# Order of the jobs in the projection pipelines that end the recurrent and attention branches: the transpose of the branch output relative to the gate projections

A Trainium2 kernel in raw Bass, reviewed for correctness before it was run.

## The reference

~~~python
import math
import jax, jax.numpy as jnp
from jax import lax
import numpy as np
D_MODEL = 1024
BATCH = 1
SEQ = 128
DEPTH = 2
DEC_BATCH = 1
DEC_SEQ = 512
PAST_LEN = 128
GRID_W = 64
ATT_HEADS = 8
ATT_QK_DIM = 64
ATT_V_DIM = 2 * ATT_QK_DIM
ATT_QK_WIDTH = ATT_HEADS * 2 * ATT_QK_DIM
ATT_WIDTH = ATT_HEADS * ATT_V_DIM
ROPE_BASE = 10000.0
ROPE_AXIS_DIM = ATT_QK_DIM // 2
Q_BLOCK = 128
CONV_WIDTH = D_MODEL
CONV_K = 3
REC_HEADS = 8
REC_DK = 128
REC_DV = D_MODEL // REC_HEADS
REC_KW = REC_HEADS * REC_DK
REC_WIDTH = REC_HEADS * REC_DV
REC_CHUNK = 32
N_BRANCH = 3
PEER_HEADS = 8
PEER_N_KEYS = 128
PEER_N_EXPERTS = PEER_N_KEYS * PEER_N_KEYS
PEER_KEY_DIM = 256
PEER_HALF = PEER_KEY_DIM // 2
PEER_TOPK = 16
PEER_BLOCK = 128
LN_EPS = 1e-5
DEEPNORM_ALPHA = (2 * DEPTH) ** 0.25
DEEPNORM_BETA = (8 * DEPTH) ** -0.25
IN_SIZES = (ATT_QK_WIDTH, ATT_QK_WIDTH, ATT_WIDTH,
            CONV_WIDTH, CONV_WIDTH, CONV_WIDTH,
            REC_KW, REC_KW, REC_KW, REC_WIDTH, REC_WIDTH,
            N_BRANCH * D_MODEL)
W_IN_COLS = sum(IN_SIZES)
kernel_name = 'hybrid_diffusion_trunk_step'
def layer_norm(x, g, b):
    xf = x.astype(jnp.float32)
    mu = jnp.mean(xf, axis=-1, keepdims=True)
    var = jnp.mean(jnp.square(xf - mu), axis=-1, keepdims=True)
    return ((xf - mu) * lax.rsqrt(var + LN_EPS) * g.astype(jnp.float32) + b.astype(jnp.float32)).astype(x.dtype)
def rms_norm(x, g):
    xf = x.astype(jnp.float32)
    y = xf * lax.rsqrt(jnp.mean(jnp.square(xf), axis=-1, keepdims=True) + LN_EPS)
    return (y * g.astype(jnp.float32)).astype(x.dtype)
def split_cols(z):
    outs, start = [], 0
    for n in IN_SIZES:
        outs.append(z[..., start:start + n])
        start += n
    return outs
def rope_axial(x):
    T = x.shape[1]
    n_rows = T // GRID_W
    rows = jnp.repeat(jnp.arange(n_rows), GRID_W)
    cols = jnp.tile(jnp.arange(GRID_W), n_rows)
    freqs = ROPE_BASE ** (-jnp.arange(0, ROPE_AXIS_DIM, 2, dtype=jnp.float32) / ROPE_AXIS_DIM)
    def rot(xa, pos):
        ang = pos.astype(jnp.float32)[:, None] * freqs[None, :]
        cos, sin = jnp.cos(ang)[None, :, None, :], jnp.sin(ang)[None, :, None, :]
        xa = xa.astype(jnp.float32)
        x1, x2 = xa[..., :ROPE_AXIS_DIM // 2], xa[..., ROPE_AXIS_DIM // 2:]
        return jnp.concatenate([x1 * cos - x2 * sin, x1 * sin + x2 * cos], axis=-1)
    out = jnp.concatenate([rot(x[..., :ROPE_AXIS_DIM], rows), rot(x[..., ROPE_AXIS_DIM:], cols)], axis=-1)
    return out.astype(x.dtype)
def diff_attention(q1, q2, k1, k2, v, lam):
    B, T, H, dq = q1.shape
    nb = T // Q_BLOCK
    scale = dq ** -0.5
    def blocks(a):
        return a.reshape(B, nb, Q_BLOCK, H, dq).transpose(1, 0, 2, 3, 4)
    def one(qs):
        a1, a2 = qs
        s1 = jnp.einsum('bqhd,bkhd->bhqk', a1, k1).astype(jnp.float32) * scale
        s2 = jnp.einsum('bqhd,bkhd->bhqk', a2, k2).astype(jnp.float32) * scale
        pmap = jax.nn.softmax(s1, axis=-1) - lam * jax.nn.softmax(s2, axis=-1)
        return jnp.einsum('bhqk,bkhv->bqhv', pmap.astype(v.dtype), v)
    o = lax.map(one, (blocks(q1), blocks(q2)))
    return o.transpose(1, 0, 2, 3, 4).reshape(B, T, H, v.shape[-1])
def short_conv(u, w, b):
    up = jnp.pad(u, ((0, 0), (1, 1), (0, 0)))
    return up[:, :-2] * w[0] + up[:, 1:-1] * w[1] + up[:, 2:] * w[2] + b
def forget_log(fx, lb, shape):
    f = lb + (1.0 - lb) * jax.nn.sigmoid(fx.astype(jnp.float32))
    return jnp.log(f).reshape(shape)
def hgrn2_scan(q, logf, inp, s0):
    B, T, H, DK = q.shape
    DV = inp.shape[-1]
    n = T // REC_CHUNK
    def chunks(a):
        return a.astype(jnp.float32).reshape(B, n, REC_CHUNK, H, a.shape[-1]).transpose(1, 0, 3, 2, 4)
    k = -jnp.expm1(logf)
    mask = jnp.tril(jnp.ones((REC_CHUNK, REC_CHUNK), dtype=bool))
    def step(S, xs):
        qc, lc, kc, ic = xs
        b = jnp.cumsum(lc, axis=2)
        rel = jnp.where(mask[:, :, None], b[:, :, :, None, :] - b[:, :, None, :, :], -jnp.inf)
        A = jnp.einsum('bhtk,bhtsk,bhsk->bhts', qc, jnp.exp(rel), kc)
        o = jnp.einsum('bhts,bhsv->bhtv', A, ic) + jnp.einsum('bhtk,bhkv->bhtv', qc * jnp.exp(b), S)
        bl = b[:, :, -1:, :]
        S = jnp.exp(bl[:, :, 0, :])[..., None] * S + jnp.einsum('bhsk,bhsv->bhkv', kc * jnp.exp(bl - b), ic)
        return S, o
    S, o = lax.scan(step, s0.astype(jnp.float32), (chunks(q), chunks(logf), chunks(k), chunks(inp)))
    o = o.transpose(1, 0, 3, 2, 4).reshape(B, T, H, DV)
    return o, S
def token_mixer(h, l, p, ctx):
    B, T, _ = h.shape
    zq, zk, zv, zb, zc, zx, rq, rff, rfb, ri, rg, zg = split_cols(h @ p['w_in'])
    q = zq.reshape(B, T, ATT_HEADS, 2, ATT_QK_DIM)
    q1, q2 = q[..., 0, :], q[..., 1, :]
    k = zk.reshape(B, T, ATT_HEADS, 2 * ATT_QK_DIM)
    v = zv.reshape(B, T, ATT_HEADS, ATT_V_DIM)
    lam_init = 0.8 - 0.6 * math.exp(-0.3 * l)
    lp = p['attn_lambda'].astype(jnp.float32)
    lam = jnp.exp(jnp.sum(lp[0] * lp[1])) - jnp.exp(jnp.sum(lp[2] * lp[3])) + lam_init
    q_r = jax.nn.silu(rq).reshape(B, T, REC_HEADS, REC_DK)
    i_r = ri.reshape(B, T, REC_HEADS, REC_DV)
    logf_f = forget_log(rff, p['lb'][0], (B, T, REC_HEADS, REC_DK))
    logf_b = forget_log(rfb, p['lb'][1], (B, T, REC_HEADS, REC_DK))
    if ctx is None:
        k1, k2, vals = k[..., :ATT_QK_DIM], k[..., ATT_QK_DIM:], v
        s0 = jnp.zeros((B, 2, REC_HEADS, REC_DK, REC_DV), jnp.float32)
    else:
        k_ctx, v_ctx, s_ctx = ctx
        k_ctx = k_ctx.astype(k.dtype)
        q1, q2 = rope_axial(q1), rope_axial(q2)
        k1 = jnp.concatenate([rope_axial(k[..., :ATT_QK_DIM]), k_ctx[..., :ATT_QK_DIM]], axis=1)
        k2 = jnp.concatenate([rope_axial(k[..., ATT_QK_DIM:]), k_ctx[..., ATT_QK_DIM:]], axis=1)
        vals = jnp.concatenate([v, v_ctx.astype(v.dtype)], axis=1)
        s0 = s_ctx
    o_att = diff_attention(q1, q2, k1, k2, vals, lam)
    o_att = (rms_norm(o_att, p['attn_subln']) * (1.0 - lam_init)).reshape(B, T, ATT_WIDTH).astype(h.dtype)
    o_conv = zb * short_conv(zc * zx, p['conv_w'], p['conv_b'])
    o_f, s_f = hgrn2_scan(q_r, logf_f, i_r, s0[:, 0])
    o_b, s_b = hgrn2_scan(q_r[:, ::-1], logf_b[:, ::-1], i_r[:, ::-1], s0[:, 1])
    g_r = jax.nn.silu(rg.reshape(B, T, REC_HEADS, REC_DV).astype(jnp.float32))
    o_rec = (rms_norm(o_f + o_b[:, ::-1], p['rec_norm']) * g_r).reshape(B, T, REC_WIDTH).astype(h.dtype)
    gates = jax.nn.sigmoid(zg.reshape(B, T, N_BRANCH, D_MODEL))
    wb = p['w_branch']
    merged = (gates[..., 0, :] * (o_att @ wb[0]) + gates[..., 1, :] * (o_conv @ wb[1])
              + gates[..., 2, :] * (o_rec @ wb[2]))
    out = merged @ p['w_out']
    new_ctx = (k, v, jnp.stack([s_f, s_b], axis=1)) if ctx is None else None
    return out, new_ctx
def peer(h, wq, keys, u_tab, v_tab):
    B, T, D = h.shape
    nb = (B * T) // PEER_BLOCK
    def one(xb):
        q = (xb @ wq).reshape(PEER_BLOCK, PEER_HEADS, 2, PEER_HALF)
        s = jnp.einsum('thpd,hpnd->thpn', q, keys).astype(jnp.float32)
        s_top, i_top = lax.top_k(s, PEER_TOPK)
        cand = s_top[:, :, 0, :, None] + s_top[:, :, 1, None, :]
        cand_idx = i_top[:, :, 0, :, None] * PEER_N_KEYS + i_top[:, :, 1, None, :]
        best, pos = lax.top_k(cand.reshape(PEER_BLOCK, PEER_HEADS, PEER_TOPK * PEER_TOPK), PEER_TOPK)
        idx = jnp.take_along_axis(cand_idx.reshape(PEER_BLOCK, PEER_HEADS, PEER_TOPK * PEER_TOPK), pos, axis=-1)
        g = jax.nn.softmax(best, axis=-1)
        ue = jnp.take(u_tab, idx, axis=0)
        ve = jnp.take(v_tab, idx, axis=0)
        act = jax.nn.gelu(jnp.einsum('td,thkd->thk', xb, ue).astype(jnp.float32), approximate=False)
        return jnp.einsum('thk,thkd->td', (g * act).astype(ve.dtype), ve)
    y = lax.map(one, h.reshape(nb, PEER_BLOCK, D))
    return y.reshape(B, T, D)
def trunk_layer(x, mod, l, p, ctx):
    sh_a, sc_a, g_a, sh_f, sc_f, g_f = jnp.split(mod.astype(x.dtype), 6, axis=-1)
    h = x * (1.0 + sc_a) + sh_a
    mix, new_ctx = token_mixer(h, l, p, ctx)
    x = layer_norm(DEEPNORM_ALPHA * x + g_a * mix, p['ln_g'][0], p['ln_b'][0])
    h = x * (1.0 + sc_f) + sh_f
    ff = peer(h, p['peer_wq'], p['peer_keys'], p['peer_u'], p['peer_v'])
    x = layer_norm(DEEPNORM_ALPHA * x + g_f * ff, p['ln_g'][1], p['ln_b'][1])
    return x, new_ctx
def setup_inputs(seed: int = 0) -> dict:
    key = jax.random.key(seed)
    ks = jax.random.split(key, 24)
    def nrm(k, shape, s):
        return jax.random.normal(k, shape, jnp.float32) * s
    d_inv = D_MODEL ** -0.5
    return {
        'x_prompt': nrm(ks[0], (BATCH, SEQ, D_MODEL), 1.0),
        'x_sample': nrm(ks[1], (DEC_BATCH, DEC_SEQ, D_MODEL), 1.0),
        'c': nrm(ks[2], (DEC_BATCH, D_MODEL), 1.0),
        'cache_attn_k': nrm(ks[3], (DEC_BATCH, DEPTH, PAST_LEN, ATT_HEADS, 2 * ATT_QK_DIM), 1.0),
        'cache_attn_v': nrm(ks[4], (DEC_BATCH, DEPTH, PAST_LEN, ATT_HEADS, ATT_V_DIM), 1.0),
        'state_hgrn': nrm(ks[5], (DEC_BATCH, DEPTH, 2, REC_HEADS, REC_DK, REC_DV), 0.3),
        'c_ctx': nrm(ks[6], (D_MODEL,), 1.0),
        'mod_w': nrm(ks[7], (DEPTH, D_MODEL, 6 * D_MODEL), 0.5 * d_inv),
        'mod_b': nrm(ks[8], (DEPTH, 6 * D_MODEL), 0.01),
        'w_in': nrm(ks[9], (DEPTH, D_MODEL, W_IN_COLS), d_inv),
        'attn_lambda': nrm(ks[10], (DEPTH, 4, ATT_QK_DIM), 0.1),
        'attn_subln': 1.0 + nrm(ks[11], (DEPTH, ATT_V_DIM), 0.02),
        'conv_w': nrm(ks[12], (DEPTH, CONV_K, CONV_WIDTH), 0.5),
        'conv_b': nrm(ks[13], (DEPTH, CONV_WIDTH), 0.01),
        'rec_lb': nrm(ks[14], (DEPTH, 2, REC_KW), 1.0),
        'rec_norm': 1.0 + nrm(ks[15], (DEPTH, REC_DV), 0.02),
        'w_branch': nrm(ks[16], (DEPTH, N_BRANCH, D_MODEL, D_MODEL), d_inv),
        'w_out': nrm(ks[17], (DEPTH, D_MODEL, D_MODEL), DEEPNORM_BETA * d_inv),
        'ln_g': 1.0 + nrm(ks[18], (DEPTH, 2, D_MODEL), 0.02),
        'ln_b': nrm(ks[19], (DEPTH, 2, D_MODEL), 0.01),
        'peer_wq': nrm(ks[20], (DEPTH, D_MODEL, PEER_HEADS * PEER_KEY_DIM), d_inv),
        'peer_keys': nrm(ks[21], (DEPTH, PEER_HEADS, 2, PEER_N_KEYS, PEER_HALF), PEER_HALF ** -0.5),
        'peer_u': nrm(ks[22], (DEPTH, PEER_N_EXPERTS, D_MODEL), d_inv),
        'peer_v': nrm(ks[23], (DEPTH, PEER_N_EXPERTS, D_MODEL), DEEPNORM_BETA),
    }
def reference(x_prompt, x_sample, c, cache_attn_k, cache_attn_v, state_hgrn, c_ctx,
              mod_w, mod_b, w_in, attn_lambda, attn_subln, conv_w, conv_b, rec_lb, rec_norm,
              w_branch, w_out, ln_g, ln_b, peer_wq, peer_keys, peer_u, peer_v):
    lb_all = jnp.cumsum(jax.nn.softmax(rec_lb.astype(jnp.float32), axis=0), axis=0)
    lb_all = lb_all - lb_all[:1]
    y_p, y_s = x_prompt, x_sample
    ks, vs, ss = [], [], []
    for l in range(DEPTH):
        p = {'w_in': w_in[l], 'attn_lambda': attn_lambda[l], 'attn_subln': attn_subln[l],
             'conv_w': conv_w[l], 'conv_b': conv_b[l], 'lb': lb_all[l], 'rec_norm': rec_norm[l],
             'w_branch': w_branch[l], 'w_out': w_out[l], 'ln_g': ln_g[l], 'ln_b': ln_b[l],
             'peer_wq': peer_wq[l], 'peer_keys': peer_keys[l], 'peer_u': peer_u[l], 'peer_v': peer_v[l]}
        m_ctx = (jax.nn.silu(c_ctx) @ mod_w[l] + mod_b[l])[None, None, :]
        y_p, (k_l, v_l, s_l) = trunk_layer(y_p, m_ctx, l, p, None)
        ks.append(k_l)
        vs.append(v_l)
        ss.append(s_l)
        m_lat = (jax.nn.silu(c) @ mod_w[l] + mod_b[l])[:, None, :]
        y_s, _ = trunk_layer(y_s, m_lat, l, p, (cache_attn_k[:, l], cache_attn_v[:, l], state_hgrn[:, l]))
    new_cache_attn_k = jnp.stack(ks, axis=1)
    new_cache_attn_v = jnp.stack(vs, axis=1)
    new_state_hgrn = jnp.stack(ss, axis=1)
    return (y_p, y_s, new_cache_attn_k, new_cache_attn_v, new_state_hgrn)
_drawn_inputs = setup_inputs
def setup_inputs(seed=0):
    import zlib
    import numpy as np
    out = dict(_drawn_inputs(seed))
    spreads = {}
    factors = {'cache_attn_k': 4.561,
     'cache_attn_v': 4.187,
     'state_hgrn': 8.0,
     'mod_b': 3.001,
     'attn_lambda': 8.0,
     'attn_subln': 31.162,
     'conv_b': 39.366,
     'rec_norm': 36.265}
    for name, (base, spread) in spreads.items():
        noise = np.random.default_rng([zlib.crc32(name.encode()), seed]).standard_normal(out[name].shape)
        drawn = base * np.exp(spread * noise) if base else spread * noise
        out[name] = __import__('jax').numpy.asarray(drawn.astype(out[name].dtype))
    for name, factor in factors.items():
        out[name] = (out[name] * factor).astype(out[name].dtype)
    return out
~~~

## The kernel before

This version passed the check below.

Parts that the change does not touch are left out, as marked.

~~~python
import math
from contextlib import ExitStack, contextmanager
import numpy as np
import concourse.bass as bass
from concourse import mybir
F32 = mybir.dt.float32
F32R = mybir.dt.float32r
U32 = mybir.dt.uint32
ALU = mybir.AluOpType
ACT = mybir.ActivationFunctionType
AX = mybir.AxisListType
P = 128
D = 1024
KT = D // P
DEPTH = 2
LAT = 512
CTX = 128
TOK = LAT + CTX
NB = TOK // P
CHUNK = 512
HALF = CHUNK // 2
HEADS = 8
QK = 64
SCALE = QK ** -0.5
LEVELS = 7
EXPERTS = 128 * 128
PH = 8
TOPK = 16
EPS = 1e-5
ALPHA = (2 * DEPTH) ** 0.25
LOWEST = -3.0e38
TINY = 2.0 ** -63
GRID_W = 64
PAD = TOK + 4
LAM_INIT = [0.8 - 0.6 * math.exp(-0.3 * l) for l in range(DEPTH)]
ZQ, ZK, ZV, ZB, ZC, ZX, RQ, RFF, RFB, RI, RG, ZG = 0, 2, 4, 6, 8, 10, 12, 14, 16, 18, 20, 22
# ... lines 37 to 46 left out
def stage(nc, *names):
    with ExitStack() as ctx:
        sems = [ctx.enter_context(nc.semaphore(n)) for n in names]
# ... lines 50 to 83 left out
def projections(nc, name, jobs, ring, beside=None):
    beside = beside or Beside()
    weighted = [job for job in jobs if isinstance(job, Job)]
    runs = [(job, e) for job in jobs for e in ((0, 1) if isinstance(job, Job) else (None,))]
    half_of, n_halves = {}, 0
    for r, (job, e) in enumerate(runs):
# ... lines 90 to 94 left out
    PIECES = 2
    with ExitStack() as ctx:
        psum = [ctx.enter_context(nc.psum_tensor(f"{name}_ps{i}", [P, 1024], F32)) for i in range(4)]
        w_high = [ctx.enter_context(nc.sbuf_tensor(f"{name}_wh{i}", [P, KT, HALF], F32R)) for i in range(2)]
        w_low = [ctx.enter_context(nc.sbuf_tensor(f"{name}_wl{i}", [P, KT, HALF], F32R)) for i in range(2)]
        with stage(nc, f"{name}_w0", f"{name}_w1", f"{name}_tile", f"{name}_free0", f"{name}_free1",
                   f"{name}_free2", f"{name}_free3", f"{name}_dve", f"{name}_act", f"{name}_high", f"{name}_low",
                   f"{name}_pool", f"{name}_turned",
                   *[f"{name}_first{i}" for i in range(PIECES)], *[f"{name}_{n}" for n in beside.names]) as (block, sems):
            w_loaded, tile_done, slot_free = sems[0:2], sems[2], sems[3:7]
            dve_steps, act_steps, high_done, low_done, pool_steps, turn_high = sems[7:13]
            first_loaded, beside.S = sems[13:13 + PIECES], sems[13 + PIECES:]
            beside.tile_done, beside.low_done, beside.split_of = tile_done, low_done, lambda c: PIECES + 2 * c + 1
            def all_empty(eng, r):
                n = done_through[r]
                for j in range(min(4, n)):
                    eng.wait_ge(slot_free[j], (n - j + 3) // 4)
            def through(job):
                r = max(q for q in range(len(runs)) if runs[q][0] is job)
                return r, done_through[r]
            beside.all_empty, beside.through = all_empty, through
            def pieces(i):
                n = KT // PIECES if i == 0 else KT
# ... lines 118 to 121 left out
            def _(sp):
# ... lines 123 to 125 left out
                sp.dma_start(ring[0][:, :, HALF:], first[:, :, HALF:]).then_inc(w_loaded[0], 16)
                beside.load(sp)
                for c, job in enumerate(weighted[1:], 1):
                    if c >= 2:
                        sp.wait_ge(low_done, splits(2 * (c - 2) + 1))
                    sp.dma_start(ring[c % 2][:], job.weights).then_inc(w_loaded[c % 2], 16)
                beside.finish(sp)
            @block.tensor
            def _(pe):
                for t, (r, m) in enumerate(tiles):
                    job, ps = runs[r][0], psum[t % 4]
                    if isinstance(job, Turn):
                        pe.wait_ge(slot_free[t % 4], t // 4)
                        pe.wait_ge(beside.ready, m + 1)
                        for k in range(KT):
                            last = nc.tensor.transpose(ps[:, k * P:(k + 1) * P], job.rows[:, m, k * P:(k + 1) * P], job.ident[:])
# ... lines 142 to 183 left out
            def _(act):
# ... lines 185 to 194 left out
                for r, (job, e) in enumerate(runs):
# ... lines 196 to 201 left out
                    for t, m in tiles_of(r):
                        if job.engine == "scalar":
                            act.wait_ge(tile_done, t + 1)
                            empty(act, job, e, t, m, steps).then_inc(slot_free[t % 4], 1)
                    beside.scalar_after_half(act, half_of[r])
                    if half_of[r] + 2 < n_halves:
                        act.wait_ge(tile_done, done_through[r])
                        split(half_of[r] + 2)
            @block.vector
            def _(dve):
# ... lines 212 to 217 left out
                split(1)
                beside.vector_first(dve, steps)
                for r, (job, e) in enumerate(runs):
                    if isinstance(job, Turn):
# ... lines 222 to 238 left out
            def _(pool):
                beside.prepare(pool)
                step = Steps(pool, pool_steps)
                for t, (r, m) in enumerate(tiles):
# ... lines 243 to 246 left out
MOD_CHUNKS = 6 * D // CHUNK
MOD_GROUPS = 4
class Modulation:
    def __init__(self, nc, ctx, name):
        self.nc = nc
        self.cond = ctx.enter_context(nc.sbuf_tensor(f"{name}_cond", [P, KT, 2], F32))
        self.csilu = ctx.enter_context(nc.sbuf_tensor(f"{name}_csilu", [P, KT, 32], F32))
        self.rows = ctx.enter_context(nc.sbuf_tensor(f"{name}_bias", [P, MOD_CHUNKS, P], F32))
        self.psum = ctx.enter_context(nc.psum_tensor(f"{name}_ps", [P, MOD_CHUNKS * P], F32))
# ... lines 256 to 287 left out
def modulation(nc, l, T, ring):
    with ExitStack() as ctx:
        mod = Modulation(nc, ctx, "mod")
        bufs = [*ring, *[ctx.enter_context(nc.sbuf_tensor(f"mod_w{i}", [P, KT, CHUNK], F32)) for i in range(4)]]
# ... lines 292 to 322 left out
def modulate_and_transpose(nc, l, T, x_src, h_split, ident, first_part):
    high, low = h_split
    with ExitStack() as ctx:
        xb = [ctx.enter_context(nc.sbuf_tensor(f"mt_x{i}", [P, D], F32)) for i in range(NB)]
        vec = ctx.enter_context(nc.sbuf_tensor("mt_vec", [P, 2, 2, D], F32))
        psum = [ctx.enter_context(nc.psum_tensor(f"mt_ps{i}", [P, D], F32)) for i in range(2)]
# ... lines 329 to 367 left out
def merge_jobs(nc, l, T, branch, h_split, branch_split, sig, merged_t, merged_split=None):
# ... lines 369 to 373 left out
    def product(c):
# ... lines 375 to 384 left out
        return evac
    gates = [Job(w_in(T, l, ZG + 2 * branch + c), h_split, True, "scalar", gate(c)) for c in range(2)]
    products = [Job(T["w_branch"][bass.ds(l, 1), branch, c].rearrange("a p k n -> (a p) k n"), branch_split, True,
                    "vector", product(c)) for c in range(2)]
    return gates, products
def half_cols(c, half):
    return slice(c * CHUNK + half * HALF, c * CHUNK + (half + 1) * HALF)
# ... lines 392 to 405 left out
def conv_branch(nc, l, T, h_split, u, y, merged_t, ring):
    with ExitStack() as ctx:
        cw = ctx.enter_context(nc.sbuf_tensor("conv_w_sb", [P, KT, 4], F32))
        out_split = [ctx.enter_context(nc.sbuf_tensor(f"conv_out_{part}", [P, KT, TOK], F32R)) for part in ("high", "low")]
        beside = ConvBeside(nc, cw, T["conv"][bass.ds(l, 1)].rearrange("a p k n -> (a p) k n"), u)
        parts = [(0, 0, TOK // 2, 1), (512, TOK // 2, LAT, 1 + TOK // 2), (512 + LAT - TOK // 2, LAT, TOK, LAT + 3)]
        def keep_c(c):
# ... lines 413 to 415 left out
        def times_c(c):
            def evac(eng, ps, m, step):
                t, n = 4 * c + m, PAD - 2
                if t == 0:
                    beside.wait(eng)
                for at, t0, t1, p0 in parts:
                    last = nc.vector.tensor_tensor(u[:, t, p0:p0 + t1 - t0], ps[:, at:at + t1 - t0], y[:, t, t0:t1], ALU.mult)
# ... lines 423 to 428 left out
        def times_b(c):
# ... lines 430 to 441 left out
            return evac
        gates, products = merge_jobs(nc, l, T, 1, h_split, out_split, u[:, :, 0:TOK], merged_t)
        projections(nc, "conv", [Job(w_in(T, l, ZC + c), h_split, True, "scalar", keep_c(c)) for c in range(2)]
                    + [Job(w_in(T, l, ZX + c), h_split, True, "vector", times_c(c)) for c in range(2)]
                    + [Job(w_in(T, l, ZB + c), h_split, True, "vector", times_b(c)) for c in range(2)] + gates + products, ring, beside)
def attention(nc, l, T, h_split, o_tok, v_tok, ring, ident):
    with ExitStack() as ctx:
        def sb(name, shape):
            return ctx.enter_context(nc.sbuf_tensor(name, shape, F32))
# ... lines 451 to 455 left out
        def token(dst, c):
            def evac(eng, ps, m, step, half):
                return nc.vector.tensor_copy(dst[:, m, half_cols(c, half)], ps[:, 0:HALF])
            return evac
        projections(nc, "qkv",
                    [Job(w_in(T, l, ZQ + c), h_split, True, "scalar", channel(q_t, c)) for c in range(2)]
                    + [Job(w_in(T, l, ZK + c), h_split, True, "scalar", channel(k_t, c)) for c in range(2)]
                    + [Job(w_in(T, l, ZV + c), h_split, False, "vector", token(v_tok, c)) for c in range(2)], ring)
        attention_core(nc, l, T, q_t, k_t, v_tok, o_tok, ring, ident)
def attention_core(nc, l, T, q_t, k_t, v_tok, o_tok, ring, ident):
    UNITS = NB
    KEYS = LAT + CTX
    with ExitStack() as ctx:
        def sb(name, shape):
            return ctx.enter_context(nc.sbuf_tensor(name, shape, F32))
# ... lines 471 to 483 left out
        ps_rot = ctx.enter_context(nc.psum_tensor("att_ps_rot", [P, LAT], F32))
        ps_s = ctx.enter_context(nc.psum_tensor("att_ps_s", [P, 2, 1024], F32))
        ps_t = ctx.enter_context(nc.psum_tensor("att_ps_t", [P, 1024], F32))
        ps_o = ctx.enter_context(nc.psum_tensor("att_ps_o", [P, 512], F32))
        with stage(nc, "ac_in", "ac_lam", "ac_lexp", "ac_rot", "ac_rotused", "ac_rope", "ac_staged", "ac_score", "ac_nmax",
# ... lines 489 to 606 left out
            def _(dve):
# ... lines 608 to 641 left out
                        if more and u < 2:
                            times_sine(h + 1, u)
                        dve.wait_ge(pv_done, n + 1 + 2 * UNITS)
                        if u == 0:
                            nc.vector.tensor_copy(k_new[:, bass.ds(h * P, P)], ps_o[:, P:2 * P]).then_inc(kn_done, 1)
                        nc.vector.tensor_copy(o_tok[:, u, bass.ds(h * P, P)], ps_o[:, 0:P]).then_inc(o_out, 1)
                    assert not more or step.n == STEPS_OF_HEAD, step.n
                STEPS_OF_HEAD = 5 * UNITS
                times_sine(0, 0)
                times_sine(0, 1)
                maxima(first, 0, 0, 0)
                over_heads(dve, body)
class NormBeside(Beside):
    names = ("column", "ms", "root", "ready")
    def __init__(self, nc, ctx, name, o_tok, scratch, weight, factor):
        def sb(n, shape):
            return ctx.enter_context(nc.sbuf_tensor(f"{name}_{n}", shape, F32))
        self.nc, self.o_tok, self.scratch, self.weight, self.factor = nc, o_tok, scratch, weight, factor
        self.column, self.fac = sb("column", [P, 1]), sb("fac", [P, 1])
        self.ms, self.rstd = sb("ms", [P, NB * HEADS]), sb("rstd", [P, NB * HEADS])
    @property
    def ready(self):
        return self.S[3]
    def load(self, sp):
        sp.dma_start(self.column[:], self.weight).then_inc(self.S[0], 16)
        if self.factor is not None:
            sp.dma_start(self.fac[:], self.factor).then_inc(self.S[0], 16)
    def vector_first(self, dve, step):
        V, ms_done, root_done = self.nc.vector, self.S[1], self.S[2]
        for b in range(NB):
            step(V.tensor_tensor(self.scratch, self.o_tok[:, b, :], self.o_tok[:, b, :], ALU.mult))
            step(V.tensor_reduce(self.ms[:, b * HEADS:(b + 1) * HEADS], self.scratch.rearrange("p (h v) -> p h v", h=HEADS), AX.X, ALU.add))
        V.tensor_scalar(self.ms[:], self.ms[:], 1.0 / P, EPS, ALU.mult, ALU.add).then_inc(ms_done, 1)
        dve.wait_ge(self.S[0], 16 if self.factor is None else 32)
        if self.factor is not None:
            step(V.tensor_scalar(self.column[:], self.column[:], self.fac[:], None, ALU.mult))
        dve.wait_ge(root_done, 1)
        step(V.reciprocal(self.rstd[:], self.rstd[:]))
        self.normalise(step)
    def normalise(self, step):
        pass
    def scalar_after_half(self, act, i):
        if i == 0:
            act.wait_ge(self.S[1], 1)
            act.activation(self.rstd[:], self.ms[:], ACT.Sqrt).then_inc(self.S[2], 1)
class AttentionBeside(NormBeside):
    def normalise(self, step):
        for b in range(NB):
            o = self.o_tok[:, b, :].rearrange("p (h v) -> p h v", h=HEADS)
            self.nc.vector.tensor_tensor(o, o, self.rstd[:, b * HEADS:(b + 1) * HEADS].unsqueeze(2).to_broadcast([P, HEADS, P]),
                                         ALU.mult).then_inc(self.ready, 1)
class BoundsBeside(Beside):
    names = ("bounds",)
    def __init__(self, lb, rows):
        self.lb, self.rows = lb, rows
    def load(self, sp):
        for j in range(2):
            sp.dma_start(self.lb[:, j, :], self.rows(j)).then_inc(self.S[0], 16)
    def prepare(self, pool):
        pool.wait_ge(self.S[0], 32)
def recurrent_branch(nc, l, T, h_split, q_t, o_tok, kk, ring, ident):
    with ExitStack() as ctx:
        i_tok = ctx.enter_context(nc.sbuf_tensor("rec_i", [P, NB, D], F32))
        def channel(c):
            def evac(eng, ps, m, step):
                return nc.scalar.activation(token_pair(q_t[:, 4 * c + m, :]), bank_pair(ps), ACT.Silu)
            return evac
        def token(c):
            def evac(eng, ps, m, step, half):
                return nc.vector.tensor_copy(i_tok[:, m, half_cols(c, half)], ps[:, 0:HALF])
            return evac
        for d, first in enumerate((RFF, RFB)):
            with ExitStack() as bounds:
                lb = bounds.enter_context(nc.sbuf_tensor(f"rec_bounds{d}", [P, 2, D], F32))
                def sig(c):
                    def evac(eng, ps, m, step, half):
                        return nc.scalar.activation(kk[:, m, half_cols(c, half)], ps[:, 0:HALF], ACT.Sigmoid)
                    return evac
                def refine(c):
                    def after(step, m, half):
                        at = half_cols(c, half)
                        step(nc.gpsimd.tensor_tensor(kk[:, m, at], kk[:, m, at], lb[:, 1, at], ALU.mult))
                        step.mark(nc.gpsimd.tensor_tensor(kk[:, m, at], kk[:, m, at], lb[:, 0, at], ALU.add))
                    return after
                jobs = []
                if d == 0:
                    jobs += [Job(w_in(T, l, RQ + c), h_split, True, "scalar", channel(c)) for c in range(2)]
                    jobs += [Job(w_in(T, l, RI + c), h_split, False, "vector", token(c)) for c in range(2)]
                jobs += [Job(w_in(T, l, first + c), h_split, False, "scalar", sig(c), "gpsimd", refine(c)) for c in range(2)]
                projections(nc, f"rf{d}", jobs, ring,
                            BoundsBeside(lb, lambda j: T["lb_rows"][d, bass.ds(l, 1), j, :].to_broadcast([P, D])))
            scan(nc, l, T, d, q_t, i_tok, kk, o_tok, ring, ident)
def recurrent_out(nc, l, T, h_split, o_tok, sig, merged_t, ring, ident):
    with ExitStack() as ctx:
        branch_split = [ctx.enter_context(nc.sbuf_tensor(f"rec_out_{part}", [P, KT, TOK], F32R)) for part in ("high", "low")]
        gate = merged_t[:].rearrange("p k t -> p (k t)").rearrange("p (b n) -> p b n", b=NB)
        beside = NormBeside(nc, ctx, "recm", o_tok, sig.rearrange("p k t -> p (k t)")[:, 0:D],
                            T["rec_norm"][bass.ds(l, 1), :].rearrange("a p -> p a"), None)
        def gated(c):
            def evac(eng, ps, m, step, half):
                return nc.scalar.activation(gate[:, m, half_cols(c, half)], ps[:, 0:HALF], ACT.Silu)
            return evac
        def times_gate(c):
            def after(step, m, half):
                for j in range(2):
                    h = 4 * c + 2 * half + j
                    at = slice(h * P, (h + 1) * P)
                    last = nc.vector.scalar_tensor_tensor(o_tok[:, m, at], o_tok[:, m, at], beside.rstd[:, m * HEADS + h:m * HEADS + h + 1],
                                                          gate[:, m, at], ALU.mult, ALU.mult)
                if h == HEADS - 1:
                    last.then_inc(beside.ready, 1)
            return after
        jobs = [Job(w_in(T, l, RG + c), h_split, False, "scalar", gated(c), "vector", times_gate(c)) for c in range(2)]
        gates, products = merge_jobs(nc, l, T, 2, h_split, branch_split, sig, merged_t)
        turn = Turn(o_tok, branch_split, beside.column[:, 0:1], ident)
        projections(nc, "recm", jobs + [gates[0], turn, gates[1]] + products, ring, beside)
class MixerEnd(AttentionBeside):
    names = (*NormBeside.names, "gate", "residual")
    def load_last(self, gate, gate_rows, turn, residual, x_rows, products, ring, mod_rows, output):
        self.gate, self.gate_rows, self.turn = gate, gate_rows, turn
        self.residual, self.x_rows, self.products = residual, x_rows, products
        self.ring, self.mod_rows, self.output = ring, mod_rows, output
    def finish(self, sp):
        gate_in, done = self.S[4:6]
        sp.wait_ge(self.tile_done, self.through(self.turn)[1])
        for cond in range(2):
            sp.dma_start(self.gate[:, cond, :], self.gate_rows(cond)).then_inc(gate_in, 16)
        self.all_empty(sp, self.through(self.products)[0])
        for b in range(NB):
            sp.dma_start(self.residual[:, b, :], self.x_rows(b)).then_inc(done, 16)
        for i in range(2):
            sp.wait_ge(self.low_done, self.split_of(self.output + i))
            sp.dma_start(self.ring[i][:], self.mod_rows(i)).then_inc(done, 16)
        sp.wait_ge(done, 16 * (NB + 2))
def attention_out(nc, l, T, h_split, o_tok, sig, merged_t, y_tok, x_tok, rows, ring, ident):
    with ExitStack() as ctx:
        branch_split = [ctx.enter_context(nc.sbuf_tensor(f"att_out_{part}", [P, KT, TOK], F32R)) for part in ("high", "low")]
        scratch = sig[:, KT // 2:, :].rearrange("p k t -> p (k t)")[:, 0:D]
        beside = MixerEnd(nc, ctx, "attm", o_tok, scratch, T["subln"][bass.ds(l, 1), :].rearrange("a p -> p a"),
                          T["lam_keep"][bass.ds(l, 1)].rearrange("a p n -> (a p) n"))
        gates, products = merge_jobs(nc, l, T, 0, h_split, branch_split, sig, merged_t, h_split)
        turn = Turn(o_tok, branch_split, beside.column[:, 0:1], ident)
        gate = o_tok[:, 0:2, :]
        def evac(c):
            def f(eng, ps, m, step, half):
                cols = half_cols(c, half)
                if c == 0 and half == 0 and m == 0:
                    eng.wait_ge(beside.S[4], 32)
                return nc.vector.tensor_tensor(y_tok[:, m, cols], ps[:, 0:HALF], gate[:, m // (NB - 1), cols], ALU.mult)
            return f
        out = [Job(T["w_out"][bass.ds(l, 1), c].rearrange("a p k n -> (a p) k n"), h_split, False, "vector", evac(c),
                   after_all=c == 0) for c in range(2)]
        beside.load_last(gate, lambda cond: mod_row(T, l, cond, 2), turn, x_tok, rows, products[1], ring,
                         lambda i: mod_weights(T, bass.ds(l + 1, 1), i), 4)
        projections(nc, "attm", [gates[0], turn, gates[1]] + products + out, ring, beside)
def prepare(nc, T, ident):
    with ExitStack() as ctx:
        def sb(name, shape):
            return ctx.enter_context(nc.sbuf_tensor(name, shape, F32))
        lb_in, rows = sb("lb_in", [2, DEPTH, D]), sb("lb_out", [2, DEPTH, 2, D])
        top, total, sel = sb("lb_top", [2, 1, D]), sb("lb_total", [2, D]), sb("lb_sel", [2, DEPTH])
        with stage(nc, "pre_in", "pre_lb", "pre_exp", "pre_dve", "pre_rows", "pre_out") as (
                block, (copied, lb_loaded, exped, dve_steps, rows_done, lb_out)):
            @block.sync
            def _(sp):
                sp.dma_start(lb_in[:], T["rec_lb"].rearrange("j d n -> d j n")).then_inc(lb_loaded, 16)
                sp.dma_start(sel[:], T["sel"][0:2, :]).then_inc(lb_loaded, 16)
                for dst, src in ((T["x_rows"][0:LAT, :], T["x_sample"]), (T["x_rows"][LAT:TOK, :], T["x_prompt"]), (ident[:], T["ident"])):
                    sp.dma_start(dst, src).then_inc(copied, 16)
                sp.wait_ge(rows_done, 1)
                sp.dma_start(T["lb_rows"].rearrange("d l a n -> d (l a n)"), rows[:].rearrange("p l a n -> p (l a n)")).then_inc(lb_out, 16)
                sp.wait_ge(lb_out, 16)
                sp.wait_ge(copied, 48)
            @block.scalar
            def _(act):
                act.wait_ge(dve_steps, 2)
                act.activation(lb_in[:], lb_in[:], ACT.Exp).then_inc(exped, 1)
            @block.vector
            def _(dve):
                step = Steps(dve, dve_steps)
                dve.wait_ge(lb_loaded, 32)
                step(nc.vector.tensor_tensor(top[:, 0, :], lb_in[:, 0, :], lb_in[:, 1, :], ALU.max))
                step(nc.vector.tensor_tensor(lb_in[:], lb_in[:], top[:].to_broadcast([2, DEPTH, D]), ALU.subtract))
                dve.wait_ge(exped, 1)
                step(nc.vector.tensor_tensor(total[:], lb_in[:, 0, :], lb_in[:, 1, :], ALU.add))
                step(nc.vector.reciprocal(total[:], total[:]))
                step(nc.vector.tensor_tensor(total[:], lb_in[:, 1, :], total[:], ALU.mult))
                for j in range(DEPTH):
                    step(nc.vector.tensor_scalar(rows[:, j, 0, :], total[:], sel[:, j:j + 1], None, ALU.mult))
                    last = nc.vector.tensor_scalar(rows[:, j, 1, :], rows[:, j, 0, :], -1.0, 1.0, ALU.mult, ALU.add)
                last.then_inc(rows_done, 1)
def scan(nc, l, T, d, q_t, i_tok, kk, o_tok, ring, ident):
    blocks = list(range(NB)) if d == 0 else list(range(NB - 1, -1, -1))
    G = HEADS // 2
    W = G * P
    UNITS, GROUPS = NB * HEADS, NB * HEADS // G
    SUB, COMPS = 32, 6
    CW = COMPS * SUB
    XW = LEVELS + 1
    CTX_BLOCK = NB - 1
    edge = P - 1 if d == 0 else 0
    upper, lower = (1, 0) if d == 0 else (0, 1)
    with ExitStack() as ctx:
        def sb(name, shape, dt=F32):
            return ctx.enter_context(nc.sbuf_tensor(f"scan{d}_{name}", shape, dt))
        levels, suffix = sb("levels", [P, XW * P], F32R), sb("suffix", [P, P], F32R)
        cmask, bmask = sb("cmask", [P, CW]), sb("bmask", [P, P // SUB, SUB])
        state, state_ctx = sb("state", [P, D]), sb("statec", [P, D])
        sides = [r[:].rearrange("p k n -> p (k n)") for r in ring]
        xs = [sb(f"x{j}", [P, XW * P]) for j in range(4)]
        lf = sb("lf", [P, W])
        lf_high, lf_low = ([sb(f"{n}{j}", [P, W], F32R) for j in range(2)] for n in ("lfh", "lfl"))
        k_dec, k_tr = ([sb(f"{n}{j}", [P, W]) for j in range(3)] for n in ("kdec", "ktr"))
        part, summed, spread = sb("part", [P, CW]), sb("summed", [P, SUB]), sb("spread", [P, P])
        weights = [sb(f"w{j}", [P, P]) for j in range(2)]
        decay = sb("decay", [P, 8])
        ps_d = [ctx.enter_context(nc.psum_tensor(f"scan{d}_ps_d{j}", [P, 1024], F32)) for j in range(2)]
        ps_a = [ctx.enter_context(nc.psum_tensor(f"scan{d}_ps_a{j}", [P, 512], F32)) for j in range(2)]
        ps_o = [ctx.enter_context(nc.psum_tensor(f"scan{d}_ps_o{j}", [P, 512], F32)) for j in range(2)]
        def cols(t, h, n=1):
            return t[:, h * P:(h + n) * P]
        def where(n):
            return blocks[n // HEADS], n % HEADS
        def group(t, g):
            return t[:, blocks[g // 2], (g % 2) * W:(g % 2 + 1) * W]
        def span_item(n):
            return 1 + n + min((n + G - 1) // G, GROUPS - 1)
        def turn_item(g):
            return span_item(G * (g - 1)) + 1 if g else 0
        with stage(nc, "sc_in", "sc_cast", "sc_gate", "sc_ln", "sc_high", "sc_low", "sc_span", "sc_exped", "sc_turned", "sc_kdec",
                   "sc_side", "sc_x", "sc_zero", "sc_a", "sc_w", "sc_o", "sc_state", "sc_dve", "sc_out") as (block, sems):
            (loaded, cast, gate_ready, ln_done, high_done, low_done, spans, exped, turned, kdec_done,
             sides_done, x_done, zeroed, a_done, w_done, o_done, s_done, dve_steps, s_out) = sems
            @block.sync
            def _(sp):
                one = bass.ds(l, 1)
                sp.dma_start(xs[0][:], T["levels"][d].rearrange("p a t -> p (a t)")).then_inc(loaded, 16)
                sp.dma_start(cols(xs[1], 0), T["suffix"][d]).then_inc(loaded, 16)
                sp.dma_start(cmask[:], T["cmask"][d]).then_inc(loaded, 16)
                sp.dma_start(bmask[:], T["bmask"]).then_inc(loaded, 16)
                sp.dma_start(state[:], T["state"][one, d].rearrange("a p n -> (a p) n")).then_inc(loaded, 16)
                sp.wait_ge(s_done, (blocks.index(CTX_BLOCK) + 1) * HEADS)
                sp.dma_start(T["new_state"][one, d].rearrange("a p n -> (a p) n"), state_ctx[:]).then_inc(s_out, 16)
                sp.wait_ge(s_out, 16)
            @block.tensor
            def _(pe):
                def turn(g):
                    x = turn_item(g)
                    ps = ps_d[x % 2]
                    pe.wait_ge(low_done, g + 1)
                    if x >= 2:
                        pe.wait_ge(exped, x - 1)
                    for m, lfp in enumerate((lf_high, lf_low)):
                        nc.tensor.matmul(ps[:, 0:W], suffix[:], lfp[g % 2][:], start=m == 0, stop=m == 1)
                    for h in range(G):
                        last = nc.tensor.transpose(ps[:, 512 + h * P:512 + (h + 1) * P], cols(group(kk, g), h), ident[:])
                    last.then_inc(spans, 1)
                def span_sums(n):
                    x, g = span_item(n), n // G
                    if x >= 2:
                        pe.wait_ge(exped, x - 1)
                    for c in (0, 512):
                        for m, lfp in enumerate((lf_high, lf_low)):
                            last = nc.tensor.matmul(ps_d[x % 2][:, c:c + 512], cols(lfp[g % 2], n % G), levels[:, c:c + 512], start=m == 0, stop=m == 1)
                    last.then_inc(spans, 1)
                def ahead(n):
                    if n < UNITS:
                        span_sums(n)
                        if n % G == 0 and n // G + 1 < GROUPS:
                            turn(n // G + 1)
                def pairs(n):
                    b, h = where(n)
# ... lines 914 to 950 left out
                pe.wait_ge(cast, 2)
                turn(0)
                ahead(0)
                ahead(1)
# ... lines 955 to 1026 left out
            def _(dve):
                step = Steps(dve, dve_steps)
                V = nc.vector
                def gates(g):
                    if g:
                        dve.wait_ge(low_done, g)
# ... lines 1033 to 1070 left out
                for j in range(2):
                    V.memset(ps_a[j][:, CW:CW + P], 0.0).then_inc(zeroed, 1)
                gates(0)
                low(0)
                gates(1)
                low(1)
                gates(2)
                decayed(0)
                dve.wait_ge(loaded, 16 * 5)
                times(0)
                times(1)
                for n in range(UNITS):
# ... lines 1083 to 1089 left out
                    if n % G == G - 1 and (n + 1) // G + 2 < GROUPS:
                        gates((n + 1) // G + 2)
                    if n:
                        carry(n - 1)
                carry(UNITS - 1)
def residual_norm(nc, l, T, name, which, y_tok, x_tok, x_from, h_tok, gate_part, x_to):
    with ExitStack() as ctx:
        def sb(n, shape):
            return ctx.enter_context(nc.sbuf_tensor(f"{name}_{n}", shape, F32))
# ... lines 1099 to 1155 left out
def first_norm(nc, l, T, y_tok, x_tok, gb, early, h_tok, h_split, x_to, ring, ident):
    high, low = h_split
    after = bass.ds(l + 1, 1)
    with ExitStack() as ctx:
        def sb(n, shape):
            return ctx.enter_context(nc.sbuf_tensor(f"ln1_{n}", shape, F32))
# ... lines 1162 to 1165 left out
        psum = [ctx.enter_context(nc.psum_tensor(f"ln1_ps{i}", [P, D], F32)) for i in range(2)]
        with stage(nc, "ln1_w0", "ln1_w1", "ln1_w2", "ln1_w3", "ln1_vec", "ln1_dve", "ln1_var", "ln1_rt", "ln1_xd", "ln1_hd", "ln1_out",
# ... lines 1168 to 1188 left out
            def _(pe):
                def chunk(i):
                    if i >= 2:
                        pe.wait_ge(w_loaded[i % 4], 16 * (i // 4 + (i % 4 >= 2)))
                    mod.multiply(i, bufs[i % 4]).then_inc(tile_done, 1)
                def turn(b):
                    pe.wait_ge(h_done, b + 1)
                    if b >= 2:
# ... lines 1197 to 1203 left out
                for b in range(NB):
                    turn(b)
                    chunk(4 + b)
                for i in range(4 + NB, MOD_CHUNKS):
# ... lines 1208 to 1221 left out
            def _(dve):
                step = Steps(dve, dve_steps)
                V = nc.vector
# ... lines 1225 to 1251 left out
def experts(nc, l, T, h_split, h_tok, y_tok, early, small, ident, u_in, v_in, ring):
    units = NB * PH
    with ExitStack() as ctx:
        def sb(name, shape, dt=F32):
            return ctx.enter_context(nc.sbuf_tensor(name, shape, dt))
        U_SLOTS = V_SLOTS = DIAGS = 8
# ... lines 1258 to 1283 left out
        ps_y = [ctx.enter_context(nc.psum_tensor(f"ex_ps_y{j}", [P, D], F32)) for j in range(2)]
        ps_q = ctx.enter_context(nc.psum_tensor("ex_ps_q", [P, 2, 2 * P], F32))
        ps_s = ctx.enter_context(nc.psum_tensor("ex_ps_s", [P, 512], F32))
        ps_h = ctx.enter_context(nc.psum_tensor("ex_ps_h", [P, D], F32))
        LEAD = 3
# ... lines 1289 to 1293 left out
        with stage(nc, "ex_in", "ex_wraw", "ex_high", "ex_low", "ex_asked", "ex_turned", "ex_scored", "ex_udone", "ex_vdone", "ex_gelu",
# ... lines 1295 to 1333 left out
            def _(dve):
                V = nc.vector
# ... lines 1336 to 1410 left out
            def _(act):
                def high(h):
# ... lines 1413 to 1415 left out
                    act.activation(w_high[h % 2][:], raw, ACT.Copy).then_inc(high_done, 1)
                def turn(n):
                    job = query_job(n)
                    b = where(n)[1]
# ... lines 1420 to 1427 left out
                rows_of(0)
                turn(0)
                high(1)
                turn(2)
                for n in range(units):
                    h, b = where(n)
# ... lines 1434 to 1440 left out
                    for s in range(TOPK):
# ... lines 1442 to 1444 left out
                        if s == TOPK // 2 - 2:
                            if n and n + LEAD < units and where(n + LEAD)[1] % 2 == 0:
                                turn(n + LEAD)
                        if s == TOPK // 2:
                            if b == 2 and h + 2 < PH:
# ... lines 1450 to 1497 left out
CHOICE_STEPS = 15
# ... lines 1499 to 1507 left out
def trunk(nc, T, depth=DEPTH, stop=None):
    with ExitStack() as ctx:
        def sb(name, shape, dt=F32):
            return ctx.enter_context(nc.sbuf_tensor(name, shape, dt))
# ... lines 1512 to 1523 left out
        u_in = [ctx.enter_context(nc.semaphore(f"u_in{s}")) for s in range(TOPK // 2)]
        v_in = [ctx.enter_context(nc.semaphore(f"v_in{s}")) for s in range(TOPK // 2)]
# ... lines 1526 to 1528 left out
        with nc.Fori(0, depth) as l:
# ... lines 1530 to 1535 left out
            with ExitStack() as peer:
                early = [peer.enter_context(nc.sbuf_tensor(f"early{i}", [P, KT, CHUNK], F32)) for i in range(2)]
                small = peer.enter_context(nc.sbuf_tensor("peer_small", [P, 2 * D], F32))
# ... lines 1539 to 1541 left out
            with ExitStack() as norm:
                x_tok = norm.enter_context(nc.sbuf_tensor("x_tok2", [P, NB, D], F32))
# ... lines 1544 to 1603 left out
OUTPUTS = {"y_prompt": (CTX, D), "y_sample": (LAT, D), "new_k": (DEPTH, CTX, D), "new_v": (DEPTH, CTX, D),
           "new_state": (DEPTH, 2, P, D)}
SCRATCH = {"x_rows": (TOK, D), "mod_rows": (DEPTH + 1, 2, 6 * D), "lb_rows": (2, DEPTH, 2, D)}
def build(nc, arrays, depth=DEPTH, stop=None):
    tensors = {n: nc.dram_tensor(f"in_{n}", a.shape, F32, kind="ExternalInput").ap() for n, a in arrays.items()}
    tensors.update({n: nc.dram_tensor(f"out_{n}", s, F32, kind="ExternalOutput").ap() for n, s in OUTPUTS.items()})
    tensors.update({n: nc.dram_tensor(n, s, F32, kind="Internal").ap() for n, s in SCRATCH.items()})
# ... lines 1611 to 1626 left out
~~~

## The change

In both `recurrent_out` and `attention_out`, the two gate projections need only `h_split`, while the `Turn` job needs the normalised branch output in `o_tok`. The change runs both gate projections back to back and places `Turn` after them, directly before the branch products that consume its transposed high/low split. The aim is for TensorE to wait less on `beside.ready`.

~~~diff
--- before.py
+++ after.py
@@ -753,9 +753,9 @@
             return after
         jobs = [Job(w_in(T, l, RG + c), h_split, False, "scalar", gated(c), "vector", times_gate(c)) for c in range(2)]
         gates, products = merge_jobs(nc, l, T, 2, h_split, branch_split, sig, merged_t)
         turn = Turn(o_tok, branch_split, beside.column[:, 0:1], ident)
-        projections(nc, "recm", jobs + [gates[0], turn, gates[1]] + products, ring, beside)
+        projections(nc, "recm", jobs + gates + [turn] + products, ring, beside)
 class MixerEnd(AttentionBeside):
     names = (*NormBeside.names, "gate", "residual")
     def load_last(self, gate, gate_rows, turn, residual, x_rows, products, ring, mod_rows, output):
         self.gate, self.gate_rows, self.turn = gate, gate_rows, turn
@@ -792,9 +792,9 @@
         out = [Job(T["w_out"][bass.ds(l, 1), c].rearrange("a p k n -> (a p) k n"), h_split, False, "vector", evac(c),
                    after_all=c == 0) for c in range(2)]
         beside.load_last(gate, lambda cond: mod_row(T, l, cond, 2), turn, x_tok, rows, products[1], ring,
                          lambda i: mod_weights(T, bass.ds(l + 1, 1), i), 4)
-        projections(nc, "attm", [gates[0], turn, gates[1]] + products + out, ring, beside)
+        projections(nc, "attm", gates + [turn] + products + out, ring, beside)
 def prepare(nc, T, ident):
     with ExitStack() as ctx:
         def sb(name, shape):
             return ctx.enter_context(nc.sbuf_tensor(name, shape, F32))
~~~

## The check

The check is the build for the chip, then a run in the instruction-level simulator with its race detector on. The run must end, and the outputs must be finite and agree with the reference within bounds. The ways it can end:

A. it passes
B. a data race: two accesses to the same memory (SBUF, PSUM or DRAM) that nothing orders, a PSUM bank conflict among them
C. a semaphore race: a wait that different increments can meet, or an increment or clear that is not ordered with a wait and can change what the wait sees
D. deadlock or hang: instructions wait on each other for ever, whether the build finds the cycle, the simulator stops, or the run times out
E. NaN or inf turns up in an output or on the way
F. wrong values: finite, but they differ from the reference by more than the check allows
G. a read of memory that was never written or still holds another tile's data, or an access out of bounds
H. the build refuses the kernel: no space, an operand or instruction that the hardware rules do not allow, or a check of the builder such as low-precision accumulation
I. the chip stops the program with an error

## The review, before the run

The reorder changes no operand and no count. What it can break is ordering that came from position in the job list.

**`branch_split` (least trusted).** `Turn` fills it: TensorE transposes five token blocks into PSUM, and the evacuation writes the high and low parts. The products read it as their split operand. They are channel-layout jobs, so every product tile needs all 640 tokens, that is, all five turned blocks.

In the code shown, the general link from an evacuation back to TensorE is the PSUM slot wait, `pe.wait_ge(slot_free[t % 4], t // 4)`. That wait proves only that tile t-4 was emptied.

Before, in `recm`:
- RG took 4 runs of 5 tiles (t = 0..19), `gates[0]` took 20..23, `turn` 24..28, `gates[1]` 29..32, and products began at 33.
- The four `gates[1]` tiles reused all four slots and so waited for tiles 25..28. All of `Turn` was evacuated before t = 33.

After, in `recm`:
- Gates take 20..27, `turn` 28..32, and products still begin at 33.
- Tile 33 waits for `slot_free[1] >= 8`, which covers tiles 1, 5, …, 29. Tile 29 is turn block 1.
- Blocks 2, 3 and 4 (tiles 30, 31, 32) may still be in evacuation when the product streams their columns.
- Tile 34 is unprotected against blocks 3 and 4, and tile 35 against block 4.

`attm` has the same gap. Gates are 0..7, turn 8..12, and the first product is t = 13, which waits for `slot_free[1] >= 3`, reaching tile 9, again block 1.

**Other waits that might close it.**
- Weight splits: the first product in `recm` is half 8. ScalarE's `split(half_of[r] + 2)` makes it after half 6, and VectorE's low part should follow the same pattern. Both now precede `Turn`, so `high_done`/`low_done` say nothing about the evacuation. Formerly half 6 came after `Turn`.
- `beside.ready` orders `o_tok` before the transpose, not the evacuation before the product.
- `turn_high` appears to pass the high part from one evacuating engine to the other.
- `after_all=c == 0` with `all_empty` is the explicit tool. `out` has it because it directly follows the products that write `h_split`. The product jobs in `merge_jobs` do not pass it.
- The conv branch also lacks it for products, but has eight gate tiles between the `times_b` jobs that should fill `out_split` and the products.

The Trainium skill's big-picture page says engines run in parallel and synchronise only through semaphores, so TensorE's program order does not cover ScalarE and VectorE writes. The remaining doubt is a special wait after `Turn` in the omitted TensorE lines. The old order did not need one.

**Checked and found safe.**
- `sig` as scratch: `gates[1]` in `attm` overwrites `sig[:, 4:]`, which `vector_first` uses as scratch, and the old `Turn` stood between them. `scalar_after_half` still makes ScalarE wait for `ms_done` after half 0, and that increment follows the last reduce. In `recm` the scratch is in `sig[:, 0:2]`, and gates come after RG half 0.
- `merged_t` as `gate`: products still follow `Turn`, which waits for all `times_gate` increments of `ready` (five, one per block).
- `o_tok` reloaded with gate rows: `finish` waits on `through(self.turn)[1]`, which is recomputed from the list.
- `split_of(self.output + i)`: only weighted jobs count, so `output = 4` still names the `w_out` chunks.
- `h_split` overwritten by attention products: both gates precede them on TensorE.
- Deadlock: gate evacuations do not depend on `Turn`; `ready` depends only on earlier RG work or on `vector_first`.
- PSUM slots, tile shapes, dtypes and SBUF space are unchanged. The arithmetic is the same if the order holds.

If the gap is real, stale or unwritten columns would also spoil values, but the unordered read and write should be reported first.

Chances: A 12%, B 78%, C 1%, D 3%, E 1%, F 2%, G 2%, H 1%, I 0%.

Forecast: B.

## The result

The version failed with a data race.

~~~text
RaceCondition: Single-core race (core 0)
READ(rec_out_high) without proper synchronization with prior op WRITE(rec_out_high) which is Activation instruction #580, but this READ is only synchronized with Activation instructions through #579.
Prior Instruction I-10584 : ACT Activation wait:S[recm_tile]>=31 out=[dt.float32r@rec_out_high_set+256:[[5120, 128], [640, 8], [1, 128]]] in=[dt.float32@recm_ps2_set:[[1024, 128], [1, 1024]], 0, dt.float32@recm_column_set:[[1, 128], [1, 1]], 0] func=ActivationFunctionType.Copy  update:S[recm_turned]++1
Current Instruction I-10095 :  PE Matmult wait:S[recm_free1]>=8 out=[dt.float32@recm_ps1_set:[[1024, 128], [1, 320]]] in=[dt.float32r@rec_out_high_set:[[5120, 128], [1, 320]], dt.float32r@recm_wh0_set:[[2048, 128], [1, 128]]] start_tensor_calc=True stop_tensor_calc=False tile_size=(128, 128) tile_position=(0, 0) 
~~~

## The repair

A later version passed the same check. Against the failing version:

~~~diff
--- before.py
+++ after.py
@@ -379,19 +379,19 @@
             step(nc.vector.tensor_tensor(token_pair(sig[:, t, :]), bank_pair(ps), token_pair(sig[:, t, :]), ALU.mult))
             if merged_split is None:
                 return nc.vector.tensor_tensor(merged_t[:, t, :], merged_t[:, t, :], sig[:, t, :], ALU.add)
             step(nc.vector.tensor_tensor(sig[:, t, :], merged_t[:, t, :], sig[:, t, :], ALU.add))
             step(nc.vector.tensor_copy(merged_split[0][:, t, :], sig[:, t, :]))
             return low_part(nc, merged_split[1][:, t, :], sig[:, t, :], merged_split[0][:, t, :])
         return evac
     gates = [Job(w_in(T, l, ZG + 2 * branch + c), h_split, True, "scalar", gate(c)) for c in range(2)]
     products = [Job(T["w_branch"][bass.ds(l, 1), branch, c].rearrange("a p k n -> (a p) k n"), branch_split, True,
-                    "vector", product(c)) for c in range(2)]
+                    "vector", product(c), after_all=c == 0) for c in range(2)]
     return gates, products
 def half_cols(c, half):
     return slice(c * CHUNK + half * HALF, c * CHUNK + (half + 1) * HALF)
 def w_in(T, l, c):
     return T["w_in"][bass.ds(l, 1), c].rearrange("a p k n -> (a p) k n")
 class ConvBeside(Beside):
     names = ("taps", "pads")
     def __init__(self, nc, taps, weights, u):
         self.nc, self.taps, self.weights, self.u = nc, taps, weights, u
~~~

## Why

**The fault.** The reorder made the first product the direct successor of `Turn`. The lines are `projections(nc, "recm", jobs + gates + [turn] + products, ring, beside)` and its twin in `attention_out`. `Turn` writes `branch_split` from the evacuating engines, and every product tile streams all 640 columns of it on TensorE. After the reorder, no wait covers all five evacuated blocks before that read.

**The count in `recm`.**
- The two RG jobs give 4 runs of 5 tiles, t = 0..19.
- The two gates give 4 tiles each, t = 20..27.
- `Turn` takes t = 28..32, one tile per token block.
- The first product is t = 33.

The message agrees. The prior write waits for `S[recm_tile]>=31`, which is tile 30, or block 2 of `Turn`. Its output starts at `rec_out_high_set+256`, the first column of block 2.

The reading matmul carries `wait:S[recm_free1]>=8`. That is the slot wait of t = 33, since 33 % 4 = 1 and 33 // 4 = 8. It is met once tiles 1, 5, …, 29 are empty, and tile 29 is only block 1.

The matmul reads columns 0..319 of `rec_out_high`. Columns 256..319 belong to block 2, whose ScalarE write (#580) nothing orders before the read. "Through #579" fits the evacuation of block 1, if ScalarE evacuates the blocks back to back; that code is among the lines left out.

**Why the old order held.** `gates[1]` stood between `Turn` (t = 24..28) and the products (t = 33 on). Its four tiles reused all four PSUM slots and so waited for tiles 25..28. Tile 28 had itself waited for tile 24. The order on `branch_split` was therefore a by-product of four intervening tiles, not an explicit wait.

**The repair.** One line does it: `"vector", product(c), after_all=c == 0) for c in range(2)]`. The job flag `after_all` is consumed in lines left out. The helper `all_empty` shows what it very likely asks for: `eng.wait_ge(slot_free[j], (n - j + 3) // 4)` for all four slots.

With n = 33 tiles before the product, the waits are 9, 8, 8, 8, which means tiles 0..32 are all empty, `Turn` included. In `attm` n = 13 gives 4, 3, 3, 3, covering tiles 0..12. Only c == 0 needs the flag, because the second product follows the first on TensorE.

On that reading this is a real semaphore wait before the read, so it cures the fault and does not merely quiet the check. The diff leaves the new job order in place, and that version passed. The rest of its hunk is unchanged context. The conv branch also gets the wait through `merge_jobs`. By the count it already had eight gate tiles before its products, and the version before the change passed without the wait, so it does not appear to be needed there.

**Not settled.** The run stopped at its first report, in `recm`. That `attm` had the same race (first product t = 13, waiting only for tile 9, block 1) follows from the count but was not run alone. Races of tiles 34 and 35, or on the low part, were not reported either. Whether the new order saves time is not shown.

## On a chip

Yes, by the argument of the code: TensorE could stream columns of `rec_out_high` before ScalarE has written them, and the products would silently use old or half-written data, depending on timing. This rests on the code and on the Trainium skill's big-picture page, which calls unsynchronised concurrent access to the same memory a real hazard. How often it would show is not run.

## The review in hindsight

The review was right, down to the tile. The deciding step was to number the tiles in both orders and ask which earlier tile each slot wait proves empty: "Tile 33 waits for `slot_free[1] >= 8`, which covers tiles 1, 5, …, 29. Tile 29 is turn block 1." The tool printed that same wait and named block 2 as the unordered write.

It then tried to close the gap with the other waits: the weight splits, `beside.ready`, `turn_high` and `after_all`. It found that none was seen to apply to the products, and it named `after_all` as the explicit tool, which is what the repair uses. It kept open the chance of a special wait in the omitted TensorE lines, and gave a reason against it: the old order did not need one. No real flaw stands out.

## What to carry to other kernels

When jobs in a pipelined list are reordered, number the tiles in both orders and check which writer each wait really covers. A PSUM slot wait of depth four, taken with the earlier slot waits on the same engine, reaches no further than the tile four places back; it says nothing about the three tiles just before. If every tile of a job reads in SBUF all that the evacuations of its direct predecessor write, it needs an explicit wait for all those evacuations, as `after_all` gives here. An order that comes from unrelated work standing in between can disappear when that work is moved.
